# Inverse square roots of the RWKV key norms and group-norm variance moved from the Pool engine to a Vector reciprocal and a Scalar square root

A Trainium2 kernel in raw Bass, reviewed for correctness before it was run.

## The reference

~~~python
import jax, jax.numpy as jnp
from jax import lax
import numpy as np
D_MODEL = 1024
BATCH = 1
SEQ = 256
DEPTH = 2
HEAD_DIM = 64
ROPE_THETA = 10000.0
NORM_EPS = 1e-6
NSA_HEADS = 6
NSA_KV_HEADS = 2
NSA_GROUP = NSA_HEADS // NSA_KV_HEADS
NSA_WIDTH = NSA_HEADS * HEAD_DIM
NSA_KV_WIDTH = NSA_KV_HEADS * HEAD_DIM
CMP_BLOCK = 32
CMP_STRIDE = 16
SLC_BLOCK = 64
SLC_TOPN = 16
WINDOW = 512
NSA_Q_BLOCK = 128
FORCE_SCORE = 1e6
MOBA_HEADS = 4
MOBA_WIDTH = MOBA_HEADS * HEAD_DIM
MOBA_BLOCK = 256
MOBA_TOPK = 3
MOBA_Q_BLOCK = 64
RWKV_WIDTH = D_MODEL - NSA_WIDTH - MOBA_WIDTH
RWKV_HEADS = RWKV_WIDTH // HEAD_DIM
DECAY_LORA = 64
AAA_LORA = 64
GATE_LORA = 128
RWKV_SHIFT_COLS = 3 * RWKV_WIDTH + DECAY_LORA + AAA_LORA + GATE_LORA
DECAY_SCALE = 0.606531
GN_EPS = 64e-5
MIX_WIDTH = NSA_WIDTH + MOBA_WIDTH + RWKV_WIDTH
IN_SPLITS = (NSA_WIDTH,) + (NSA_KV_WIDTH,) * 6 + (NSA_HEADS * 3,) + (MOBA_WIDTH,) * 3 + (RWKV_SHIFT_COLS,)
IN_COLS = sum(IN_SPLITS)
N_EXPERTS = 16
N_EXPERT_GROUPS = 4
EXPERTS_PER_GROUP = N_EXPERTS // N_EXPERT_GROUPS
TOP_K = 2
EXPERT_FF = 256
kernel_name = 'hybrid_nsa_moba_rwkv7_groupmoe'
def split_cols(t, sizes):
    offs, acc = [], 0
    for s in sizes[:-1]:
        acc += s
        offs.append(acc)
    return jnp.split(t, offs, axis=-1)
def rms_norm(x, gain):
    xf = x.astype(jnp.float32)
    y = xf * lax.rsqrt(jnp.mean(xf * xf, axis=-1, keepdims=True) + NORM_EPS)
    return (y * gain.astype(jnp.float32)).astype(x.dtype)
def rope_tables(positions):
    inv = ROPE_THETA ** (-jnp.arange(0, HEAD_DIM, 2, dtype=jnp.float32) / HEAD_DIM)
    ang = positions.astype(jnp.float32)[..., None] * inv
    return jnp.cos(ang), jnp.sin(ang)
def apply_rope(x, cos, sin):
    x1, x2 = jnp.split(x, 2, axis=-1)
    c = cos[:, :, None, :].astype(x.dtype)
    s = sin[:, :, None, :].astype(x.dtype)
    return jnp.concatenate([x1 * c - x2 * s, x2 * c + x1 * s], axis=-1)
def masked_softmax(s, mask):
    s = jnp.where(mask, s.astype(jnp.float32), -jnp.inf)
    m = jnp.max(s, axis=-1, keepdims=True)
    e = jnp.where(mask, jnp.exp(s - jnp.where(jnp.isfinite(m), m, 0.0)), 0.0)
    return e / jnp.maximum(jnp.sum(e, axis=-1, keepdims=True), 1e-30)
def gather_blocks(blocks, idx):
    return jax.vmap(jax.vmap(lambda bl, ix: bl[ix]))(blocks, idx)
def nsa_compress(t, w1, w2, pos):
    S = t.shape[1]
    n_cmp = (S - CMP_BLOCK) // CMP_STRIDE + 1
    idx = jnp.arange(n_cmp)[:, None] * CMP_STRIDE + jnp.arange(CMP_BLOCK)[None, :]
    blk = t[:, idx] + pos[None, None, :, None, :]
    h = jax.nn.gelu(jnp.einsum('bnlhd,lde->bnhe', blk, w1))
    return jnp.einsum('bnhe,ef->bnhf', h, w2)
def nsa_mixer(q, kc, vc, ks, vs, kw, vw, gates, cos, sin, phi_w1, phi_w2, phi_pos):
    B, S = q.shape[:2]
    KV, G, QB = NSA_KV_HEADS, NSA_GROUP, NSA_Q_BLOCK
    scale = HEAD_DIM ** -0.5
    n_cmp = (S - CMP_BLOCK) // CMP_STRIDE + 1
    n_slc = S // SLC_BLOCK
    n_top = min(SLC_TOPN, n_slc)
    cmp_end = jnp.arange(n_cmp) * CMP_STRIDE + CMP_BLOCK - 1
    k_cmp = apply_rope(nsa_compress(kc, phi_w1[0], phi_w2[0], phi_pos[0]), cos[:, cmp_end], sin[:, cmp_end])
    v_cmp = nsa_compress(vc, phi_w1[1], phi_w2[1], phi_pos[1])
    c_start = jnp.arange(n_cmp) * CMP_STRIDE
    s_start = jnp.arange(n_slc) * SLC_BLOCK
    overlap = (jnp.minimum(c_start[:, None] + CMP_BLOCK, s_start[None, :] + SLC_BLOCK)
               - jnp.maximum(c_start[:, None], s_start[None, :]))
    cmp_to_slc = jnp.clip(overlap, 0, None).astype(jnp.float32) / CMP_BLOCK
    ks_blk = ks.reshape(B, n_slc, SLC_BLOCK, KV, HEAD_DIM).transpose(0, 3, 1, 2, 4)
    vs_blk = vs.reshape(B, n_slc, SLC_BLOCK, KV, HEAD_DIM).transpose(0, 3, 1, 2, 4)
    kw_pad = jnp.pad(kw, ((0, 0), (WINDOW, 0), (0, 0), (0, 0)))
    vw_pad = jnp.pad(vw, ((0, 0), (WINDOW, 0), (0, 0), (0, 0)))
    blk_id = jnp.arange(n_slc)
    def chunk(ci):
        s0 = ci * QB
        t = s0 + jnp.arange(QB)
        qb = lax.dynamic_slice_in_dim(q, s0, QB, axis=1).reshape(B, QB, KV, G, HEAD_DIM)
        gb = jax.nn.sigmoid(lax.dynamic_slice_in_dim(gates, s0, QB, axis=1)).reshape(B, QB, KV, G, 3)
        s_c = jnp.einsum('bqhgd,bnhd->bhgqn', qb, k_cmp) * scale
        p_c = masked_softmax(s_c, cmp_end[None, :] <= t[:, None])
        o_c = jnp.einsum('bhgqn,bnhd->bqhgd', p_c.astype(v_cmp.dtype), v_cmp)
        imp = jnp.einsum('bhgqn,ns->bhqs', p_c, cmp_to_slc)
        cur = t // SLC_BLOCK
        cand = blk_id[None, :] <= cur[:, None]
        forced = (blk_id[None, :] == 0) | (blk_id[None, :] == cur[:, None]) | (blk_id[None, :] == cur[:, None] - 1)
        score = jnp.where(cand, jnp.where(forced, FORCE_SCORE, imp), -1.0)
        _, idx = lax.top_k(score, n_top)
        k_sel = gather_blocks(ks_blk, idx)
        v_sel = gather_blocks(vs_blk, idx)
        kpos = idx[..., None] * SLC_BLOCK + jnp.arange(SLC_BLOCK)
        m_s = (idx <= cur[:, None])[..., None] & (kpos <= t[:, None, None])
        n_keys = n_top * SLC_BLOCK
        s_s = jnp.einsum('bqhgd,bhqnkd->bhgqnk', qb, k_sel) * scale
        p_s = masked_softmax(s_s.reshape(B, KV, G, QB, n_keys), m_s.reshape(B, KV, 1, QB, n_keys))
        o_s = jnp.einsum('bhgqm,bhqmd->bqhgd', p_s.astype(vs.dtype), v_sel.reshape(B, KV, QB, n_keys, HEAD_DIM))
        kwb = lax.dynamic_slice_in_dim(kw_pad, s0, QB + WINDOW, axis=1)
        vwb = lax.dynamic_slice_in_dim(vw_pad, s0, QB + WINDOW, axis=1)
        kpos_w = s0 - WINDOW + jnp.arange(QB + WINDOW)
        dist = t[:, None] - kpos_w[None, :]
        m_w = (kpos_w[None, :] >= 0) & (dist >= 0) & (dist < WINDOW)
        s_w = jnp.einsum('bqhgd,bkhd->bhgqk', qb, kwb) * scale
        p_w = masked_softmax(s_w, m_w)
        o_w = jnp.einsum('bhgqk,bkhd->bqhgd', p_w.astype(vw.dtype), vwb)
        o = gb[..., 0:1] * o_c + gb[..., 1:2] * o_s + gb[..., 2:3] * o_w
        return o.reshape(B, QB, NSA_WIDTH)
    out = lax.map(chunk, jnp.arange(S // QB))
    return jnp.moveaxis(out, 0, 1).reshape(B, S, NSA_WIDTH)
def moba_mixer(q, k, v):
    B, S = q.shape[:2]
    H, QB = MOBA_HEADS, MOBA_Q_BLOCK
    scale = HEAD_DIM ** -0.5
    nb = -(-S // MOBA_BLOCK)
    pad = nb * MOBA_BLOCK - S
    kp = jnp.pad(k, ((0, 0), (0, pad), (0, 0), (0, 0)))
    vp = jnp.pad(v, ((0, 0), (0, pad), (0, 0), (0, 0)))
    k_blk = kp.reshape(B, nb, MOBA_BLOCK, H, HEAD_DIM).transpose(0, 3, 1, 2, 4)
    v_blk = vp.reshape(B, nb, MOBA_BLOCK, H, HEAD_DIM).transpose(0, 3, 1, 2, 4)
    k_mean = jnp.mean(k_blk.astype(jnp.float32), axis=3).astype(k.dtype)
    n_top = min(MOBA_TOPK, nb)
    n_sel = n_top * MOBA_BLOCK
    blk_id = jnp.arange(nb)
    def chunk(ci):
        s0 = ci * QB
        t = s0 + jnp.arange(QB)
        own = s0 // MOBA_BLOCK
        qb = lax.dynamic_slice_in_dim(q, s0, QB, axis=1)
        gate = jnp.einsum('bqhd,bhnd->bhqn', qb, k_mean).astype(jnp.float32)
        gate = jnp.where(blk_id < own, gate, -jnp.inf)
        _, idx = lax.top_k(gate, n_top)
        valid = idx < own
        k_sel = gather_blocks(k_blk, idx)
        v_sel = gather_blocks(v_blk, idx)
        s_sel = jnp.einsum('bqhd,bhqnkd->bhqnk', qb, k_sel).reshape(B, H, QB, n_sel)
        m_sel = jnp.broadcast_to(valid[..., None], (B, H, QB, n_top, MOBA_BLOCK)).reshape(B, H, QB, n_sel)
        k_own = lax.dynamic_slice_in_dim(kp, own * MOBA_BLOCK, MOBA_BLOCK, axis=1)
        v_own = lax.dynamic_slice_in_dim(vp, own * MOBA_BLOCK, MOBA_BLOCK, axis=1)
        s_own = jnp.einsum('bqhd,bkhd->bhqk', qb, k_own)
        m_own = jnp.broadcast_to((own * MOBA_BLOCK + jnp.arange(MOBA_BLOCK))[None, :] <= t[:, None], (B, H, QB, MOBA_BLOCK))
        p = masked_softmax(jnp.concatenate([s_sel, s_own], axis=-1) * scale,
                           jnp.concatenate([m_sel, m_own], axis=-1)).astype(v.dtype)
        o = (jnp.einsum('bhqm,bhqmd->bqhd', p[..., :n_sel], v_sel.reshape(B, H, QB, n_sel, HEAD_DIM))
             + jnp.einsum('bhqk,bkhd->bqhd', p[..., n_sel:], v_own))
        return o.reshape(B, QB, MOBA_WIDTH)
    out = lax.map(chunk, jnp.arange(S // QB))
    return jnp.moveaxis(out, 0, 1).reshape(B, S, MOBA_WIDTH)
def _rwkv7_step(state, inp):
    r_t, w_t, k_t, v_t, kk_t, a_t = inp
    sa = jnp.einsum('bhvk,bhk->bhv', state, -kk_t)
    state = (state * w_t[:, :, None, :] + sa[..., None] * (kk_t * a_t)[:, :, None, :]
             + v_t[..., None] * k_t[:, :, None, :])
    return state, jnp.einsum('bhvk,bhk->bhv', state, r_t)
def rwkv7_mixer(feat, mu, w_up, w0, a_up, a0, g_up, k_k, k_a, r_k, ln_w, ln_b):
    B, S, _ = feat.shape
    H, N = RWKV_HEADS, HEAD_DIM
    prev = jnp.pad(feat, ((0, 0), (1, 0), (0, 0)))[:, :-1]
    feat = feat + (prev - feat) * mu
    r, k, v, wd, ad, gd = split_cols(feat, (RWKV_WIDTH,) * 3 + (DECAY_LORA, AAA_LORA, GATE_LORA))
    decay = jnp.exp(-DECAY_SCALE * jax.nn.sigmoid((w0 + jnp.tanh(wd) @ w_up).astype(jnp.float32)))
    a = jax.nn.sigmoid(a0 + ad @ a_up)
    g = jax.nn.sigmoid(gd) @ g_up
    heads = lambda t: t.reshape(B, S, H, N).astype(jnp.float32)
    kk = heads(k * k_k)
    kk = kk / jnp.maximum(jnp.sqrt(jnp.sum(kk * kk, axis=-1, keepdims=True)), 1e-12)
    k = k * (1 + (a - 1) * k_a)
    rh, kh, vh = heads(r), heads(k), heads(v)
    xs = tuple(jnp.moveaxis(t, 1, 0) for t in (rh, heads(decay), kh, vh, kk, heads(a)))
    _, ys = lax.scan(_rwkv7_step, jnp.zeros((B, H, N, N), jnp.float32), xs)
    y = jnp.moveaxis(ys, 0, 1)
    mean = jnp.mean(y, axis=-1, keepdims=True)
    var = jnp.mean(jnp.square(y - mean), axis=-1, keepdims=True)
    y = ((y - mean) * lax.rsqrt(var + GN_EPS)).reshape(B, S, RWKV_WIDTH) * ln_w + ln_b
    bonus = (jnp.sum(rh * kh * r_k, axis=-1, keepdims=True) * vh).reshape(B, S, RWKV_WIDTH)
    return ((y + bonus) * g).astype(feat.dtype)
def moe_ffn(h, w_router, router_bias, w_gate, w_up, w_down):
    B, S, D = h.shape
    ht = h.reshape(B * S, D)
    T = ht.shape[0]
    aff = jax.nn.sigmoid((ht @ w_router).astype(jnp.float32))
    biased = (aff + router_bias.astype(jnp.float32)).reshape(T, N_EXPERT_GROUPS, EXPERTS_PER_GROUP)
    grp_score = jnp.sum(lax.top_k(biased, TOP_K)[0], axis=-1)
    best = jnp.argmax(grp_score, axis=-1)
    in_grp = jnp.take_along_axis(biased, best[:, None, None], axis=1)[:, 0]
    _, loc = lax.top_k(in_grp, TOP_K)
    eidx = best[:, None] * EXPERTS_PER_GROUP + loc
    wsel = jnp.take_along_axis(aff, eidx, axis=-1)
    wsel = wsel / jnp.sum(wsel, axis=-1, keepdims=True)
    combine = jnp.sum(jax.nn.one_hot(eidx, N_EXPERTS, dtype=jnp.float32) * wsel[..., None], axis=1).astype(ht.dtype)
    y = jnp.zeros_like(ht)
    for e in range(N_EXPERTS):
        he = jax.nn.silu(ht @ w_gate[e]) * (ht @ w_up[e])
        y = y + combine[:, e:e + 1] * (he @ w_down[e])
    return y.reshape(B, S, D)
def setup_inputs(seed: int = 0) -> dict:
    key = jax.random.key(seed)
    ks = jax.random.split(key, 40)
    f32 = jnp.float32
    nrm = lambda k, shape, s: jax.random.normal(k, shape, f32) * s
    D, L = D_MODEL, DEPTH
    offset = jax.random.randint(ks[2], (BATCH, 1), 0, 4096, dtype=jnp.int32)
    return {
        'x': nrm(ks[0], (BATCH, SEQ, D), 1.0),
        'c': nrm(ks[1], (BATCH, D), 1.0),
        'positions': offset + jnp.arange(SEQ, dtype=jnp.int32)[None, :],
        'w_mod': nrm(ks[3], (L, D, 6 * D), 0.5 * D ** -0.5),
        'b_mod': nrm(ks[4], (L, 6 * D), 0.02),
        'norm_mix': 1.0 + nrm(ks[5], (L, D), 0.05),
        'norm_ffn': 1.0 + nrm(ks[6], (L, D), 0.05),
        'w_in': nrm(ks[7], (L, D, IN_COLS), D ** -0.5),
        'nsa_phi_w1': nrm(ks[8], (L, 2, CMP_BLOCK, HEAD_DIM, HEAD_DIM), (CMP_BLOCK * HEAD_DIM) ** -0.5),
        'nsa_phi_w2': nrm(ks[9], (L, 2, HEAD_DIM, HEAD_DIM), HEAD_DIM ** -0.5),
        'nsa_phi_pos': nrm(ks[10], (L, 2, CMP_BLOCK, HEAD_DIM), 0.1),
        'rwkv_mu': jax.random.uniform(ks[11], (L, RWKV_SHIFT_COLS), f32),
        'rwkv_w_up': nrm(ks[12], (L, DECAY_LORA, RWKV_WIDTH), DECAY_LORA ** -0.5),
        'rwkv_w0': nrm(ks[13], (L, RWKV_WIDTH), 0.5),
        'rwkv_a_up': nrm(ks[14], (L, AAA_LORA, RWKV_WIDTH), 0.5 * AAA_LORA ** -0.5),
        'rwkv_a0': nrm(ks[15], (L, RWKV_WIDTH), 0.5),
        'rwkv_g_up': nrm(ks[16], (L, GATE_LORA, RWKV_WIDTH), GATE_LORA ** -0.5),
        'rwkv_k_k': 0.85 + nrm(ks[17], (L, RWKV_WIDTH), 0.05),
        'rwkv_k_a': 1.0 + nrm(ks[18], (L, RWKV_WIDTH), 0.05),
        'rwkv_r_k': nrm(ks[19], (L, RWKV_HEADS, HEAD_DIM), 0.1),
        'rwkv_ln_w': 1.0 + nrm(ks[20], (L, RWKV_WIDTH), 0.05),
        'rwkv_ln_b': nrm(ks[21], (L, RWKV_WIDTH), 0.02),
        'norm_nsa_out': 1.0 + nrm(ks[22], (L, NSA_WIDTH), 0.05),
        'norm_moba_out': 1.0 + nrm(ks[23], (L, MOBA_WIDTH), 0.05),
        'w_out': nrm(ks[24], (L, MIX_WIDTH, D), MIX_WIDTH ** -0.5),
        'w_router': nrm(ks[25], (D, N_EXPERTS), D ** -0.5),
        'router_bias': nrm(ks[26], (N_EXPERTS,), 0.01),
        'moe_w_gate': nrm(ks[27], (L, N_EXPERTS, D, EXPERT_FF), D ** -0.5),
        'moe_w_up': nrm(ks[28], (L, N_EXPERTS, D, EXPERT_FF), D ** -0.5),
        'moe_w_down': nrm(ks[29], (L, N_EXPERTS, EXPERT_FF, D), EXPERT_FF ** -0.5),
        'norm_final': 1.0 + nrm(ks[30], (D,), 0.05),
    }
def reference(x, c, positions, w_mod, b_mod, norm_mix, norm_ffn, w_in, nsa_phi_w1, nsa_phi_w2,
              nsa_phi_pos, rwkv_mu, rwkv_w_up, rwkv_w0, rwkv_a_up, rwkv_a0, rwkv_g_up, rwkv_k_k,
              rwkv_k_a, rwkv_r_k, rwkv_ln_w, rwkv_ln_b, norm_nsa_out, norm_moba_out, w_out,
              w_router, router_bias, moe_w_gate, moe_w_up, moe_w_down, norm_final):
    B, S, D = x.shape
    cos, sin = rope_tables(positions)
    c_act = jax.nn.silu(c)
    for l in range(DEPTH):
        mod = (c_act @ w_mod[l] + b_mod[l])[:, None, :]
        sh1, sc1, g1, sh2, sc2, g2 = jnp.split(mod, 6, axis=-1)
        h = rms_norm(x, norm_mix[l]) * (1 + sc1) + sh1
        proj = h @ w_in[l]
        (nq, nkc, nvc, nks, nvs, nkw, nvw, ngate, mq, mk, mv, rfeat) = split_cols(proj, IN_SPLITS)
        kvh = lambda t: t.reshape(B, S, NSA_KV_HEADS, HEAD_DIM)
        mh = lambda t: t.reshape(B, S, MOBA_HEADS, HEAD_DIM)
        o_nsa = nsa_mixer(apply_rope(nq.reshape(B, S, NSA_HEADS, HEAD_DIM), cos, sin),
                          kvh(nkc), kvh(nvc), apply_rope(kvh(nks), cos, sin), kvh(nvs),
                          apply_rope(kvh(nkw), cos, sin), kvh(nvw),
                          ngate.reshape(B, S, NSA_HEADS, 3), cos, sin,
                          nsa_phi_w1[l], nsa_phi_w2[l], nsa_phi_pos[l])
        o_moba = moba_mixer(apply_rope(mh(mq), cos, sin), apply_rope(mh(mk), cos, sin), mh(mv))
        o_rwkv = rwkv7_mixer(rfeat, rwkv_mu[l], rwkv_w_up[l], rwkv_w0[l], rwkv_a_up[l], rwkv_a0[l],
                             rwkv_g_up[l], rwkv_k_k[l], rwkv_k_a[l], rwkv_r_k[l], rwkv_ln_w[l], rwkv_ln_b[l])
        mix = jnp.concatenate([rms_norm(o_nsa, norm_nsa_out[l]), rms_norm(o_moba, norm_moba_out[l]), o_rwkv], axis=-1)
        x = x + g1 * (mix @ w_out[l])
        h2 = rms_norm(x, norm_ffn[l]) * (1 + sc2) + sh2
        x = x + g2 * moe_ffn(h2, w_router, router_bias, moe_w_gate[l], moe_w_up[l], moe_w_down[l])
    return rms_norm(x, norm_final)
_drawn_inputs = setup_inputs
def setup_inputs(seed=0):
    import zlib
    import numpy as np
    out = dict(_drawn_inputs(seed))
    spreads = {}
    factors = {'rwkv_k_k': 16.36, 'rwkv_ln_b': 8.0, 'rwkv_ln_w': 2.928}
    for name, (base, spread) in spreads.items():
        noise = np.random.default_rng([zlib.crc32(name.encode()), seed]).standard_normal(out[name].shape)
        drawn = base * np.exp(spread * noise) if base else spread * noise
        out[name] = __import__('jax').numpy.asarray(drawn.astype(out[name].dtype))
    for name, factor in factors.items():
        out[name] = (out[name] * factor).astype(out[name].dtype)
    return out
~~~

## The kernel before

This version passed the check below.

Parts that the change does not touch are left out, as marked.

~~~python
import math
from contextlib import ExitStack
import concourse.bass as bass
from concourse import mybir
F32 = mybir.dt.float32
BF16 = mybir.dt.bfloat16
I32 = mybir.dt.int32
ALU = mybir.AluOpType
ACT = mybir.ActivationFunctionType
AX = mybir.AxisListType.X
P = 128
SEQ, D, DEPTH = 256, 1024, 2
TB = SEQ // P
KD = D // P
HD = 64
NH, NKV = 6, 2
NSA_W, MOBA_W, RW = 384, 256, 384
CMP_BLOCK, CMP_STRIDE = 32, 16
NC = (SEQ - CMP_BLOCK) // CMP_STRIDE + 1
EPS, GN_EPS = 1e-6, 64e-5
DECAY = 0.606531
SCALE = HD ** -0.5
CH = 64
NCH = SEQ // CH
LEVELS = [1, 2, 4, 8, 16, 32]
E, FF = 16, 256
NEG = -1e30
NF = 11
IN_SLOTS = [(1938, 512), (2450, 512), (2962, 384), (0, 512), (512, 512), (1024, 402), (1426, 512)]
RING = 3
MIX_SLOTS = len(IN_SLOTS) + 2
LAYER_SLOTS = MIX_SLOTS + 3 * E // 2
MODJ = 12
C_IDENT, C_CAUSAL, C_BLK, C_ONES = 0, 128, 512, 640
# ... lines 35 to 37 left out
V_LNW, V_LNB, V_NSA, V_MOBA, V_POS, V_END = 74, 77, 80, 83, 85, 117
# ... lines 39 to 102 left out
class Chain:
# ... lines 104 to 110 left out
    def fill_up(self, total):
        assert self.n < total, self.n
        self.sync()
        self.eng.sem_inc(self.sem, total - self.n)
def trunk(nc, x, c, positions, w_mod, b_mod, norm_mix, norm_ffn, w_in, phi_w1, phi_w2, phi_pos,
          mu, w_up, w0, a_up, a0, g_up, k_k, k_a, r_k, ln_w, ln_b, nsa_out, moba_out, w_out,
          w_router, router_bias, moe_g, moe_u, moe_d, norm_final, table, out):
    with ExitStack() as ctx:
        def sb(name, shape, dt=F32):
            return ctx.enter_context(nc.sbuf_tensor(name, shape, dt))
        def sem(name):
            return ctx.enter_context(nc.semaphore(name))
# ... lines 123 to 206 left out
        TA = big[:, 0].rearrange("p i (n s) -> p i n s", n=NCH)
        ysq = big[:, 4]
        fflat = feat[:].rearrange("p a b -> p (a b)")
        Mst, Arb, Ark = (sub(fflat, 768 * i, [2, TB, 3, CH]) for i in range(3))
        yT = sub(fflat, 0, [3, SEQ])
        def head_of(t):
            if t < 12:
                i, hb, branch = t % 6 // 2, t % 2, t // 6
                v = (vsel, vwin)[branch]
                h = 3 * hb + i
                return i, hb, 3 + branch, (lambda k: v[:, k, hb * HD:(hb + 1) * HD]), (branch + 1, h)
            i, hb = (t - 12) // 2, t % 2
            h = 2 * i + hb
            return 5 + i, hb, 7 + i, (lambda k: vmob[:, k, h * HD:(h + 1) * HD]), (0, h)
        banks = [ctx.enter_context(nc.psum_tensor(f"bank{i}", [P, 512], F32)) for i in range(8)]
        s_const = sem("constants_loaded")
        s_setup = {e: sem(f"{e}_setup_steps") for e in ("vector", "scalar", "tensor", "gpsimd")}
        s_vs, s_as, s_ps = sem("vector_steps"), sem("scalar_steps"), sem("gpsimd_steps")
        s_vm, s_am = sem("vector_moe_steps"), sem("scalar_moe_steps")
        s_gate = sem("tensor_gate")
        s_fill = {"a": sem("banks_filled_for_scalar"), "v": sem("banks_filled_for_vector")}
        s_drain = {"a": sem("banks_drained_by_scalar"), "v": sem("banks_drained_by_vector")}
        s_slot = [sem(f"ring_slot{i}_loaded") for i in range(RING)]
        s_modl = [sem(f"modulation_half{i}_loaded") for i in range(2)]
        s_modu = sem("modulation_half_used")
        s_acc = sem("modulation_chunk_summed")
        s_small = sem("layer_vectors_loaded")
        s_smallw = sem("layer_small_weights_loaded")
        s_grow = sem("gate_bias_loaded")
        s_gused = sem("gate_rows_used")
        s_ss = sem("square_sums_ready")
        s_ms = sem("mean_squares_ready")
        s_rstd = sem("rstd_ready")
        s_xn = sem("normalised_rows_ready")
        s_x = sem("residual_updated")
        s_mix = sem("features_shifted")
        s_lin = sem("lora_tanh_ready")
        s_lsg = sem("lora_sigmoid_ready")
        s_sq = sem("key_squares_ready")
        s_kn = sem("key_norms_clamped")
        s_kni = sem("key_norms_inverted")
        s_cum = sem("decay_sums_ready")
        s_exp = sem("decay_exponentials_ready")
        s_rk = sem("bonus_products_ready")
        s_til = sem("scaled_operands_ready")
        s_ra = sem("rope_products_ready")
        s_rot = sem("rope_rows_ready")
        s_cw = sem("compress_windows_ready")
        s_cb = sem("compress_blocks_ready")
        s_ct = sem("compress_tanh_in")
        s_ct2 = sem("compress_tanh_out")
        s_cgr = sem("compress_gelu_ready")
        s_ckr = sem("compress_key_rows_ready")
        s_cs = sem("compress_scores_ready")
        s_ce = sem("compress_exp_ready")
        s_cp = sem("compress_probs_ready")
        s_gs = sem("branch_gates_ready")
        s_mask = sem("level_masks_ready")
        s_mm = sem("inverse_matrix_ready")
        s_sc = sem("scores_masked")
        s_ex = sem("scores_exponentiated")
        s_yv = sem("variance_ready")
        s_yr = sem("variance_inverted")
        s_mixT = sem("rwkv_mix_ready")
        s_o = sem("attention_rows_ready")
        s_comb = sem("combine_ready")
        s_gu = sem("gate_up_filled")
        s_th = sem("gate_tanh_ready")
        s_he = sem("hidden_ready")
        s_hT = sem("hiddenT_filled")
        s_hTs = sem("hiddenT_ready")
        s_dn = sem("expert_down_done")
        s_y = sem("expert_sum_filled")
        s_out = sem("output_stored")
        plan = bank_plan()
        index = {n: i for i, (n, _) in enumerate(plan)}
        assert len(index) == len(plan)
        order_of, total = {}, {"a": 0, "v": 0}
        for n, e in plan:
            total[e] += 1
            order_of[n] = total[e]
        drainer = dict(plan)
        def filled(eng, l, name):
            e = drainer[name]
            eng.wait_ge(s_fill[e], l * total[e] + order_of[name])
            return banks[index[name] % 8]
        def drained(eng, l, name):
            e = drainer[name]
            eng.wait_ge(s_drain[e], l * total[e] + order_of[name])
        def con(at, n, p0=0, p1=P):
            return cst[p0:p1, at:at + n]
        def bc(ap, axis, n):
            v = ap.unsqueeze(axis)
            shape = list(v.shape)
            shape[axis] = n
            return v.to_broadcast(shape)
        V_STEPS, A_STEPS, G_STEPS = 1024, 512, 256
        SET_C, SET_ANG = 1, 13
        SMALL, SMALLW = 15, 6
        SLOT_LOADS = 16 * (3 + E)
        s_on = sem("attention_values_ready")
# ... lines 308 to 422 left out
        def _(pe):
            expected = []
            def hold():
                pe.sem_inc(s_gate, 1)
            def fill(l, name, small=False):
                i = index[name]
# ... lines 429 to 446 left out
            with pe.Fori(0, DEPTH) as l:
# ... lines 448 to 703 left out
                headsums("gm", yT)
                pe.wait_ge(s_yv, l * 2 + 1)
                headsums("gv", ysq)
                pe.wait_ge(s_o, l + 1)
# ... lines 708 to 758 left out
        def _(act):
            A = nc.scalar.activation
            su = Chain(act, s_setup["scalar"])
            act.wait_ge(s_setup["vector"], SET_C)
            su(A(cact[:, 8:16], cact[:, 0:8], ACT.Tanh, scale=0.5))
            act.wait_ge(s_setup["vector"], SET_ANG)
            for w in range(2):
                for half in range(2):
# ... lines 767 to 772 left out
            with act.Fori(0, DEPTH) as l:
                a = Chain(act, s_as, l * A_STEPS)
                expected = [n for n, e in plan if e == "a"]
                def take(name):
                    assert expected.pop(0) == name, name
                    return filled(act, l, name)
                def free(ins):
                    ins.then_inc(s_drain["a"], 1)
                act.wait_ge(s_x, l * 2 + 1)
                square_sum(a, [(xs[:, t, :], D) for t in range(TB)], 0)
                act.sem_inc(s_ss, 1)
                def to_T(prefix, at):
                    for j in (0, 2):
                        b = take(f"{prefix}{j}")
                        for kk in range(2):
                            k = 2 * j + kk
                            ins = A(actT[:, k, :], b[:, kk * SEQ:(kk + 1) * SEQ], ACT.Identity,
                                    scale=amod[:, at // 2 + k:at // 2 + k + 1], bias=modc[:, at + k:at + k + 1])
                            if kk:
                                free(ins)
                to_T("hT", 0)
                for j in range(6):
                    b = take(f"rf{j}")
                    n = min(2, NF - 2 * j)
                    free(A(feat[:, 2 * j:2 * j + n, 1:SEQ + 1], b[:, 0:n * SEQ].rearrange("p (a t) -> p a t", a=n), ACT.Copy))
                b = take("cT")
                free(A(kcT, b[:].rearrange("p (a t) -> p a t", a=2), ACT.Copy))
                drained(act, l, "cT")
                for half in range(2):
                    for h in range(NKV):
                        act.dma_start(cS[64 * half:64 * half + 64, :, h, 0:SEQ - half], kcT[64 * h:64 * h + 64, :, half:SEQ]
                                      ).then_inc(s_cw, 16)
                act.wait_ge(s_mix, l * 6 + 6)
                A(feat[0:64, 9, 1:SEQ + 1], feat[0:64, 9, 1:SEQ + 1], ACT.Tanh).then_inc(s_lin, 1)
                A(feat[:, 10, 1:SEQ + 1], feat[:, 10, 1:SEQ + 1], ACT.Tanh, scale=0.5).then_inc(s_lin, 1)
                for name, dst, bias in (("lw", 0, 0), ("la", 3, 3), ("lg", 6, None)):
                    for part, tiles in ((0, (0, 1)), (1, (2,))):
                        b = take(f"{name}{part}")
                        for n, i in enumerate(tiles):
                            src = b[:, n * SEQ:(n + 1) * SEQ]
                            if bias is None:
                                ins = A(big[:, dst, i, :], src, ACT.Copy)
                            else:
                                ins = A(big[:, dst, i, :], src, ACT.Tanh, scale=0.5, bias=vx[:, bias + i:bias + i + 1])
                        free(ins)
                act.wait_ge(s_gt, l + 1)
                A(gsig[:], gsig[:], ACT.Tanh, scale=0.5).then_inc(s_gth, 1)
                act.wait_ge(s_cum, l + 1)
                a(A(big[:, 2], big[:, 1], ACT.Exp))
                a.sync()
                A(big[:, 0], big[:, 0], ACT.Exp)
                A(big[:, 1], big[:, 1], ACT.Exp, scale=-1.0).then_inc(s_exp, 1)
                for t in range(TB):
                    free(A(rows[:, 0, t, :], take(f"rv{t}")[:, 0:RW], ACT.Copy))
                for i in range(5):
                    b = take(f"qk{i}")
                    n = min(2, 9 - 2 * i)
                    free(A(qkT[:, 2 * i:2 * i + n, :], b[:, 0:n * SEQ].rearrange("p (a t) -> p a t", a=n), ACT.Copy))
                act.wait_ge(s_ct, l + 1)
                A(cg[:, 2], cg[:, 1], ACT.Tanh, scale=math.sqrt(2 / math.pi)).then_inc(s_ct2, 1)
                act.wait_ge(s_cs, l + 1)
                A(cSb, cSb, ACT.Exp, scale=SCALE).then_inc(s_ce, 1)
                for n, w in enumerate("abk"):
                    for t in range(TB):
                        free(A(rows[:, 1 + n, t, :], take(f"row{w}{t}")[:, 0:RW], ACT.Copy))
                six = "p (t i s) -> p t i s"
                def six_of(b):
                    return b[:, 0:RW].rearrange(six, t=TB, i=3)
                for kind, n in mixed_steps():
                    if kind == "head":
                        if n < 16:
                            drained(act, l, f"S{n}")
                            for j, (c0, c1) in enumerate(((0, P), (P, 3 * P))):
                                ins = A(Ssb[:, n % 2, c0:c1], Ssb[:, n % 2, c0:c1], ACT.Exp, scale=-1.0,
                                        bias=amx[:, n, j:j + 1], accum_out=asm[:, n, j:j + 1])
                            ins.then_inc(s_ex, 1)
                        if 1 <= n <= 16:
                            free(A(PTs[:, (n - 1) % 2, :], take(f"T{n - 1}")[:, 0:3 * P], ACT.Copy))
                    elif kind == "x":
                        for b2 in range(2):
                            free(A(Xm[:, b2], six_of(take(f"x{n}{b2}")), ACT.Copy))
                    elif kind == "w1":
                        for b2 in range(2):
                            free(A(W1[:, b2], six_of(take(f"w1{b2}")), ACT.Copy))
                    elif kind == "tw":
                        for b2 in range(2):
                            free(A(Ub[:, b2], six_of(take(f"ub{b2}")), ACT.Copy))
                        for c2 in range(2):
                            free(A(TA.rearrange("p i (t c) s -> p c t i s", c=2)[:, c2], six_of(take(f"ta{c2}")), ACT.Copy))
                free(A(yT[:, 0:2, :], take("ys0")[:].rearrange("p (a t) -> p a t", a=2), ACT.Copy))
                free(A(yT[:, 2, :], take("ys1")[:, 0:SEQ], ACT.Copy))
                act.wait_ge(s_on, l + 1)
                square_sum(a, [(onsa[:, t, :], NSA_W) for t in range(TB)] + [(omob[:, t, :], MOBA_W) for t in range(TB)], 2)
                act.sem_inc(s_ss, 1)
                for j, tiles in ((0, (0, 1)), (1, (2, 3)), (2, (4,))):
                    b = take(f"mT{j}")
                    for n, i in enumerate(tiles):
                        ins = A(actT[:, i, :], b[:, n * SEQ:(n + 1) * SEQ], ACT.Copy, scale=vec[:, V_NSA + i:V_NSA + i + 1])
                    free(ins)
                act.wait_ge(s_x, l * 2 + 2)
                square_sum(a, [(xs[:, t, :], D) for t in range(TB)], 6)
                act.sem_inc(s_ss, 1)
                to_T("h2T", 16)
                assert not expected
                drained(act, l, "route")
                A(rt[:, 32:64], rt[:, 0:32], ACT.Tanh, scale=0.5).then_inc(s_rt, 1)
                a.fill_up(A_STEPS)
                with act.Fori(0, E // 2) as q:
                    for j in range(2):
                        n = l * 2 * E + q * 4 + 2 * j
                        for t in range(TB):
                            act.wait_ge(s_gu, n + t + 1)
                            A(th_s[:, t, :], banks[4 + t][:, 0:FF], ACT.Tanh, scale=0.5).then_inc(s_th, 1)
                        for t in range(TB):
                            act.wait_ge(s_hT, n + t + 1)
                            A(heT_s[:, t], banks[6 + t][:, 0:FF].rearrange("p (k t) -> p k t", k=2), ACT.Copy).then_inc(s_hTs, 1)
            fa = Chain(act, s_am)
            act.wait_ge(s_x, 2 * DEPTH + 1)
            square_sum(fa, [(xs[:, t, :], D) for t in range(TB)], 8)
            act.sem_inc(s_ss, 1)
        @block.gpsimd
        def _(pool):
            g = nc.gpsimd
            su = Chain(pool, s_setup["gpsimd"])
            su(g.memset(posi[:], 0))
            su(g.memset(mhalf[:], -0.5))
            def inverse_root(src, w):
                return g.tensor_tensor(src, src, mhalf[:].to_broadcast([P, w]), ALU.pow)
            def rstd(base, n, at, w):
                pool.wait_ge(s_ms, base + n)
                inverse_root(stat[:, at:at + w], w).then_inc(s_rstd, 1)
            su.sync()
            with pool.Fori(0, DEPTH) as l:
                gc = Chain(pool, s_ps, l * G_STEPS)
                rstd(l * 3, 1, 0, 2)
                for n, (name, dsts) in enumerate((("q", None), ("k", (3, 4)), ("g", (5,)), ("m", (7,)))):
                    for t in range(TB):
                        pool.wait_ge(s_ra, l * 8 + 2 * n + t + 1)
                        pa, pb = ropeA[:, t], ropeB[:, t]
                        if name == "q":
                            v = [z[:, 0:384].rearrange("p (b i d) -> p i b d", b=2, i=3) for z in (pa, pb)]
                            o = qrot[:, t, 0:3, :].rearrange("p i (b d) -> p i b d", b=2)
                        else:
                            v = [z[:, 0:256].rearrange("p (i b d) -> p i b d", i=2, b=2) for z in (pa, pb)]
                            o = qrot[:, t, dsts[0]:dsts[0] + 2, :].rearrange("p i (b d) -> p i b d", b=2)
                        g.tensor_tensor(o[:, :, :, 0:32], v[0][:, :, :, 0:32], v[1][:, :, :, 32:64], ALU.subtract)
                        g.tensor_tensor(o[:, :, :, 32:64], v[0][:, :, :, 32:64], v[1][:, :, :, 0:32], ALU.add).then_inc(s_rot, 1)
                pool.wait_ge(s_cw, (l + 1) * 64)
                for kv in range(2):
                    w = cS[:, kv].rearrange("p h (m s) -> p s h m", s=CMP_STRIDE)
                    for hi in range(2):
                        pos = vec[:, V_POS + 16 * kv + 8 * hi:V_POS + 16 * kv + 8 * hi + 8]
                        ins = g.tensor_tensor(blk[:, kv, 8 * hi:8 * hi + 8, :].rearrange("p j (h n) -> p j h n", h=2),
                                              w[:, 0:16:2, :, hi:hi + NC], bc(bc(pos, 2, 2), 3, NC), ALU.add)
                ins.then_inc(s_cb, 1)
                pool.wait_ge(s_kn, l + 1)
                inverse_root(big[:, 5].rearrange("p i t -> p (i t)"), 3 * SEQ).then_inc(s_kni, 1)
                drained(pool, l, "mb11")
                filled(pool, l, "bo1")
                for n in range(len(LEVELS)):
                    if n >= 2:
                        filled(pool, l, f"x{n - 2}1")
                    if n == 2:
                        pool.wait_ge(s_mm, l * 2 + 2)
                    off = (mo0, mo1)[n % 2].rearrange("p b t i s -> p (b t i) s")
                    g.tensor_tensor(off, Mst.rearrange("p b t i s -> p (b t i) s"), bc(con(C_LEVEL + n * CH, CH), 1, 12),
                                    ALU.mult).then_inc(s_mask, 1)
                pool.wait_ge(s_yv, l * 2 + 2)
                inverse_root(big[:, 5].rearrange("p i t -> p (i t)"), 3 * SEQ).then_inc(s_yr, 1)
                rstd(l * 3, 2, 2, 4)
                rstd(l * 3, 3, 6, 2)
            rstd(DEPTH * 3, 1, 8, 2)
        @block.vector
        def _(dve):
            v = nc.vector
            su = Chain(dve, s_setup["vector"])
            ts, tt, stt = v.tensor_scalar, v.tensor_tensor, v.scalar_tensor_tensor
            dve.wait_ge(s_const, 16 * 7)
            dve.wait_ge(s_setup["tensor"], 1)
            su(v.tensor_copy(cact[:, 0:8], banks[0][:, 0:8]))
            assert su.n == SET_C
            ang, kk, r, sn, cs = (sub(rt, 96 * n, [3, 32]) for n in (0, 1, 2, 4, 3))
            C1 = round(2 * math.pi * 32) / 32
            C2 = round((2 * math.pi - C1) * 2 ** 18) / 2 ** 18
            C3 = 2 * math.pi - C1 - C2
            LIM = 3.1415925
            for ins in (lambda: v.tensor_copy(stat[:, 10:13], posi[:]),
                        lambda: tt(ang, bc(con(C_INV, 32), 1, 3), bc(stat[:, 10:13], 2, 32), ALU.mult),
                        lambda: ts(kk, ang, 1 / (2 * math.pi), 12582912.0, ALU.mult, ALU.add),
                        lambda: ts(kk, kk, 12582912.0, None, ALU.subtract),
                        lambda: stt(r, kk, -C1, ang, ALU.mult, ALU.add),
                        lambda: stt(r, kk, -C2, r, ALU.mult, ALU.add),
                        lambda: stt(r, kk, -C3, r, ALU.mult, ALU.add),
                        lambda: ts(sn, r, LIM, -LIM, ALU.min, ALU.max),
                        lambda: ts(cs, r, math.pi / 2, None, ALU.add),
                        lambda: ts(kk, cs, LIM, -2 * math.pi, ALU.is_gt, ALU.mult),
                        lambda: tt(cs, cs, kk, ALU.add),
                        lambda: ts(cs, cs, LIM, -LIM, ALU.min, ALU.max)):
                su(ins())
                su.sync()
            assert su.n == SET_ANG, su.n
            su(v.memset(zero16[:], 0.0))
            su(v.memset(st[:, 0], 0.0))
            dve.wait_ge(s_setup["scalar"], 5)
            su(stt(cact[:, 16:24], cact[:, 8:16], 1.0, cact[:, 0:8], ALU.add, ALU.mult))
            su.sync()
            su(ts(cact[:, 16:24], cact[:, 16:24], 0.5, None, ALU.mult))
            su.sync()
            dve.sem_inc(s_he, 2)
            dve.sem_inc(s_x, 1)
            with dve.Fori(0, DEPTH) as l:
                d = Chain(dve, s_vs, l * V_STEPS)
# ... lines 985 to 1000 left out
                def mod_sum(j):
# ... lines 1002 to 1004 left out
                    for h in range(2):
# ... lines 1006 to 1018 left out
                        dve.wait_ge(s_modu, l * 2 * MODJ + 2 * j + h + 1)
                    dve.sem_inc(s_acc, 1)
                def mod_out(j):
                    b = take(f"mod{j}")
# ... lines 1023 to 1091 left out
                for t in range(TB):
                    rope(f"q{t}", t, 0, [(0, 0, 6)], [])
                    dve.wait_ge(s_ra, l * 8 + t + 1)
                    dve.sem_inc(s_drain["v"], 1)
                mod_sum(9), mod_out(8)
                free(rope("k0", 0, 1, [(0, 0, 2), (128, 256, 2)], [(vsel[:, 0, :], 128, 128)]))
                mod_sum(10), mod_out(9)
                free(rope("k1", 1, 1, [(0, 0, 2), (128, 256, 2)], [(vsel[:, 1, :], 128, 128)]))
                free(rope("g0", 0, 2, [(0, 146, 4)], [(vwin[:, 0, :], 0, 128), (gsig[:, 0, :], 128, 18)]))
                mod_sum(11), mod_out(10)
                free(rope("g1", 1, 2, [(0, 146, 4)], [(vwin[:, 1, :], 0, 128), (gsig[:, 1, :], 128, 18)]))
                drained(dve, l, "g1")
                dve.sem_inc(s_gt, 1)
                free(rope("m0", 0, 3, [(0, 0, 4)], [(vmob[:, 0, :], 256, 256)]))
                mod_out(11)
                free(rope("m1", 1, 3, [(0, 0, 4)], [(vmob[:, 1, :], 256, 256)]))
                drained(dve, l, "m1")
                d(stt(amod[:, 8:16], modc[:, 24:32], 1.0, vec[:, V_NFFN:V_NFFN + 8], ALU.add, ALU.mult))
                R, K, V = (feat[:, 3 * i:3 * i + 3, 1:SEQ + 1] for i in range(3))
                spare = mo1.rearrange("p b t i s -> p (b t i s)").rearrange("p (i t) -> p i t", i=3)
                for i in range(3):
                    d(ts(big[:, 4, i], K[:, i], vec[:, V_KK + i:V_KK + i + 1], None, ALU.mult))
                d.sync()
                tt(big[:, 5], big[:, 4], big[:, 4], ALU.mult).then_inc(s_sq, 1)
                dve.wait_ge(s_lin, l * 2 + 2)
                ts(feat[:, 10, 1:SEQ + 1], feat[:, 10, 1:SEQ + 1], 0.5, 0.5, ALU.mult, ALU.add).then_inc(s_lsg, 1)
                drained(dve, l, "lg1")
                d(ts(big[:, 0], big[:, 0], -DECAY / 2, -DECAY / 2, ALU.mult, ALU.add))
                d(ts(big[:, 3], big[:, 3], 0.5, 0.5, ALU.mult, ALU.add))
                d.sync()
                for i in range(3):
                    d(v.tensor_tensor_scan(big[:, 1, i], con(C_RESET, SEQ), big[:, 0, i], 0.0, ALU.mult, ALU.add))
                d.sync()
                tt(big[:, 0], big[:, 1], big[:, 0], ALU.subtract).then_inc(s_cum, 1)
                for i in range(3):
                    d(ts(spare[:, i], big[:, 3, i], vec[:, V_KA + i:V_KA + i + 1], vx[:, 6 + i:7 + i], ALU.mult, ALU.add))
                d.sync()
                d(tt(K, K, spare, ALU.mult))
                for part, (t0, t1) in ((0, (0, 2)), (1, (2, 3))):
                    b = take(f"kn{part}")
                    free(ts(big[:, 5, t0:t1].rearrange("p i t -> p (i t)"), b[:, 0:(t1 - t0) * SEQ], 1e-24, None, ALU.max))
                drained(dve, l, "kn1")
                dve.sem_inc(s_kn, 1)
                dve.wait_ge(s_kni, l + 1)
                d(tt(big[:, 4], big[:, 4], big[:, 5], ALU.mult))
                d.sync()
                for i in range(3):
                    ins = stt(big[:, 5, i], R[:, i], vec[:, V_RK + i:V_RK + i + 1], K[:, i], ALU.mult, ALU.mult)
                ins.then_inc(s_rk, 1)
                dve.wait_ge(s_exp, l + 1)
                stt(big[:, 0].rearrange("p i t -> p (i t)"), big[:, 4].rearrange("p i t -> p (i t)"), -1.0,
                    big[:, 0].rearrange("p i t -> p (i t)"), ALU.mult, ALU.mult).then_inc(s_til, 1)
                dve.wait_ge(s_til, l * 4 + 1)
                d(tt(big[:, 4], big[:, 4], big[:, 3], ALU.mult))
                d.sync()
                tt(big[:, 4], big[:, 4], big[:, 1], ALU.mult).then_inc(s_til, 1)
                dve.wait_ge(s_til, l * 4 + 2)
                tt(big[:, 1], K, big[:, 1], ALU.mult).then_inc(s_til, 1)
                d(v.tensor_copy(pl[:], big[:, 2].rearrange("p i (n s) -> p i n s", n=NCH)[:, :, :, CH - 1]))
                d.sync()
                tt(big[:, 2], R, big[:, 2], ALU.mult).then_inc(s_til, 1)
                for part, (t0, t1) in ((0, (0, 2)), (1, (2, 3))):
                    b = take(f"bo{part}")
                    free(tt(big[:, 3, t0:t1], b[:, 0:(t1 - t0) * SEQ].rearrange("p (i t) -> p i t", t=SEQ), V[:, t0:t1], ALU.mult))
                dve.wait_ge(s_gth, l + 1)
                d(ts(gsig[:], gsig[:], 0.5, 0.5, ALU.mult, ALU.add))
                b = take("ch")
                free(v.tensor_copy(cg[:, 0], b[0:HD, 0:4 * NC]))
                drained(dve, l, "ch")
                seq(lambda: tt(cg[:, 1], cg[:, 0], cg[:, 0], ALU.mult),
                    lambda: ts(cg[:, 1], cg[:, 1], 0.044715, 1.0, ALU.mult, ALU.add))
                d.sync()
                tt(cg[:, 1], cg[:, 1], cg[:, 0], ALU.mult).then_inc(s_ct, 1)
                dve.wait_ge(s_ct2, l + 1)
                d(stt(cg[:, 3], cg[:, 2], 1.0, cg[:, 0], ALU.add, ALU.mult))
                d.sync()
                ts(cg[:, 3], cg[:, 3], 0.5, None, ALU.mult).then_inc(s_cgr, 1)
                filled(dve, l, "qk4")
                d(v.memset(cPb, 0.0))
                d(v.memset(cVb, 0.0))
                d.sync()
# ... lines 1173 to 1200 left out
                seq(lambda: v.tensor_reduce(cst2[:, 12:24], c12, AX, ALU.add),
                    lambda: ts(cst2[:, 12:24], cst2[:, 12:24], 1e-30, None, ALU.max),
                    lambda: v.reciprocal(cst2[:, 24:36], cst2[:, 12:24]))
                d.sync()
                w12 = cst2[:, 24:36].rearrange("p (h t i) -> p h t i", h=2, t=TB)
# ... lines 1206 to 1228 left out
                for kind, n in mixed_steps():
                    if kind == "head":
                        if n < 16:
                            b = take(f"S{n}")
                            if n >= 2:
                                filled(dve, l, f"T{n - 2}")
                            dve.sem_inc(s_vgate, 1)
                            for j, (c0, c1) in enumerate(((0, P), (P, 3 * P))):
                                ins = v.tensor_tensor_reduce(out=Ssb[:, n % 2, c0:c1], in0=b[:, c0:c1], in1=con(C_CAUSAL + c0, c1 - c0),
# ... lines 1238 to 1240 left out
                        if n >= 2:
                            u = n - 2
                            branch, h = head_of(u)[4]
                            b = take(f"O{u}")
                            d(v.reciprocal(awt[:, u, :], asm[:, u, :]))
                            d.sync()
                            if branch:
# ... lines 1248 to 1265 left out
                        for w, M_ in (("t", Tm), ("tt", TTm)):
                            if w == "t" and n == len(LEVELS) - 1:
                                continue
                            for b2 in range(2):
                                b = take(f"{w}{n}{b2}")
                                o = M_[:, b2].rearrange("p t i s -> p (t i s)")
                                free(tt(o, b[:, 0:RW], o, ALU.add))
                    elif kind == "u":
                        t, c2 = n // 2, n % 2
                        q = slice(64 * c2, 64 * c2 + 64)
                        for b2 in range(2):
                            b = take(f"u{n}{b2}")
                            free(tt(Um[q, b2, t], b[q, 0:3 * HD].rearrange("p (i s) -> p i s", i=3), Ub[q, b2, t], ALU.add))
                    elif kind == "g":
                        b = take(f"g{n}s")
                        free(tt(gtmp[:], b[:, 0:3 * HD].rearrange("p (i s) -> p i s", i=3), st[:, n], ALU.add))
                        drained(dve, l, f"g{n}s")
                        tt(st[:, n + 1], gtmp[:], bc(pl[:, :, n], 2, HD), ALU.mult).then_inc(s_st, 1)
                        dve.wait_ge(s_st, l * (NCH - 1) + n + 1)
                d.sync()
                drained(dve, l, "O15")
                dve.sem_inc(s_on, 1)
                drained(dve, l, "ys1")
                for c2 in range(2):
                    b = take(f"yu{c2}")
                    y4 = yT.rearrange("p i (t c s) -> p c t i s", t=TB, c=2)[:, c2]
                    free(tt(y4, b[:, 0:RW].rearrange("p (t i s) -> p t i s", t=TB, i=3), y4, ALU.add))
                drained(dve, l, "yu1")
                yf, sf, rf_ = (z.rearrange("p i t -> p (i t)") for z in (yT, ysq, big[:, 5]))
                for part, (c0, c1) in ((0, (0, 512)), (1, (512, 768))):
                    b = take(f"gm{part}")
                    free(stt(yf[:, c0:c1], b[:, 0:c1 - c0], -1.0 / HD, yf[:, c0:c1], ALU.mult, ALU.add))
                drained(dve, l, "gm1")
                tt(sf, yf, yf, ALU.mult).then_inc(s_yv, 1)
                for part, (c0, c1) in ((0, (0, 512)), (1, (512, 768))):
                    b = take(f"gv{part}")
                    free(ts(rf_[:, c0:c1], b[:, 0:c1 - c0], 1.0 / HD, GN_EPS, ALU.mult, ALU.add))
                drained(dve, l, "gv1")
                dve.sem_inc(s_yv, 1)
                dve.wait_ge(s_yr, l + 1)
                seq(lambda: tt(yf, yf, rf_, ALU.mult))
                d.sync()
                for i in range(3):
                    d(ts(yT[:, i], yT[:, i], vec[:, V_LNW + i:V_LNW + i + 1], vec[:, V_LNB + i:V_LNB + i + 1], ALU.mult, ALU.add))
                seq(lambda: tt(yf, yf, big[:, 3].rearrange("p i t -> p (i t)"), ALU.add))
                d.sync()
                tt(actT[:, 5:8, :], yT, big[:, 6], ALU.mult).then_inc(s_mixT, 1)
                mean_square(2, 2, [(2, 4, NSA_W), (4, 6, MOBA_W)])
                for t in range(TB):
                    d(ts(onsa[:, t], onsa[:, t], stat[:, 2 + t:3 + t], None, ALU.mult))
                for t in range(TB):
                    ins = ts(omob[:, t], omob[:, t], stat[:, 4 + t:5 + t], None, ALU.mult)
                    if t == 0:
                        d(ins)
                ins.then_inc(s_o, 1)
                def add_to_residual(b, g, t, half, signal):
                    h = slice(512 * half, 512 * half + 512)
                    tmp = junkv[:, (2 * half + t) % 2]
                    ins = tt(tmp, b[:], gate_rows[:, g, h], ALU.mult)
                    return ins, (lambda: tt(xs[:, t, h], xs[:, t, h], tmp, ALU.add))
                for half in range(2):
                    for t in range(TB):
                        b = take(f"out{2 * half + t}")
                        d.sync()
                        ins, add = add_to_residual(b, 0, t, half, None)
                        free(ins)
                        drained(dve, l, f"out{2 * half + t}")
                        d(add())
                d.sync()
                dve.sem_inc(s_x, 1)
                normalised(3, 6)
                to_T("h2T", 16)
                b = take("route")
                free(v.tensor_copy(rt[:, 0:32], b[:, 0:32]))
                dve.wait_ge(s_rt, l + 1)
                aff, bia = rt[:, 32:64], rt[:, 64:96]
                d(ts(aff, aff, 0.5, 0.5, ALU.mult, ALU.add))
# ... lines 1343 to 1375 left out
                seq(lambda: tt(sel.rearrange("p (g e) -> p g e", e=4), sel.rearrange("p (g e) -> p g e", e=4), bc(rt[:, 152:160], 2, 4), ALU.mult),
                    lambda: tt(sel, sel, aff, ALU.mult),
                    lambda: v.tensor_reduce(rt[:, 192:194], sel.rearrange("p (t e) -> p t e", t=TB), AX, ALU.add),
                    lambda: v.reciprocal(rt[:, 194:196], rt[:, 192:194]),
                    lambda: ts(rt[:, 194:196], rt[:, 194:196], 0.5, None, ALU.mult),
                    lambda: tt(comb[:], sel.rearrange("p (t e) -> p t e", t=TB), bc(rt[:, 194:196], 2, E), ALU.mult))
# ... lines 1382 to 1394 left out
                for half in range(2):
                    for t in range(TB):
# ... lines 1397 to 1401 left out
                        dve.wait_ge(s_yd, l * 8 + 2 * n + 2)
                dve.sem_inc(s_x, 1)
            fv = Chain(dve, s_vm)
            dve.wait_ge(s_ss, DEPTH * 3 + 1)
# ... lines 1406 to 1411 left out
_INS = ["x", "c", "positions", "w_mod", "b_mod", "norm_mix", "norm_ffn", "w_in", "nsa_phi_w1", "nsa_phi_w2",
# ... lines 1413 to 1441 left out
def kernel(**inputs):
# ... lines 1443 to 1448 left out
    for name, a in [(n, inputs[n]) for n in _INS] + [("shape_table", shape_table())]:
        a = _np.ascontiguousarray(a)
        arrays[f"in_{name}_dram"] = a
        args.append(nc.dram_tensor(f"in_{name}_dram", a.shape, _mybir.dt.from_np(a.dtype), kind="ExternalInput").ap())
    args.append(nc.dram_tensor("out_0_dram", (1, SEQ, D), F32, kind="ExternalOutput").ap())
# ... lines 1454 to 1457 left out
~~~

## The change

The two wide inverse square roots over `big[:, 5]`, one for the per-head key norms and one for the group-norm variance, ran on Pool as a power of −0.5 over 768 columns. They now run as `v.reciprocal` on Vector followed by an in-place `ACT.Sqrt` on Scalar. The existing semaphores `s_kn`/`s_kni` and `s_yv`/`s_yr` carry the handoff there and back. Pool keeps only the narrow `rstd` roots, so it can go straight from the compress windows to the level masks.

~~~diff
--- before.py
+++ after.py
@@ -242,10 +242,10 @@
         s_mix = sem("features_shifted")
         s_lin = sem("lora_tanh_ready")
         s_lsg = sem("lora_sigmoid_ready")
         s_sq = sem("key_squares_ready")
-        s_kn = sem("key_norms_clamped")
-        s_kni = sem("key_norms_inverted")
+        s_kn = sem("key_norms_inverted")
+        s_kni = sem("key_norm_roots_ready")
         s_cum = sem("decay_sums_ready")
         s_exp = sem("decay_exponentials_ready")
         s_rk = sem("bonus_products_ready")
         s_til = sem("scaled_operands_ready")
@@ -264,10 +264,10 @@
         s_mask = sem("level_masks_ready")
         s_mm = sem("inverse_matrix_ready")
         s_sc = sem("scores_masked")
         s_ex = sem("scores_exponentiated")
-        s_yv = sem("variance_ready")
-        s_yr = sem("variance_inverted")
+        s_yv = sem("centred_squares_and_variance_ready")
+        s_yr = sem("variance_inverse_roots_ready")
         s_mixT = sem("rwkv_mix_ready")
         s_o = sem("attention_rows_ready")
         s_comb = sem("combine_ready")
         s_gu = sem("gate_up_filled")
@@ -821,8 +821,10 @@
                 a(A(big[:, 2], big[:, 1], ACT.Exp))
                 a.sync()
                 A(big[:, 0], big[:, 0], ACT.Exp)
                 A(big[:, 1], big[:, 1], ACT.Exp, scale=-1.0).then_inc(s_exp, 1)
+                act.wait_ge(s_kn, l + 1)
+                A(big[:, 5], big[:, 5], ACT.Sqrt).then_inc(s_kni, 1)
                 for t in range(TB):
                     free(A(rows[:, 0, t, :], take(f"rv{t}")[:, 0:RW], ACT.Copy))
                 for i in range(5):
                     b = take(f"qk{i}")
@@ -860,8 +862,10 @@
                         for c2 in range(2):
                             free(A(TA.rearrange("p i (t c) s -> p c t i s", c=2)[:, c2], six_of(take(f"ta{c2}")), ACT.Copy))
                 free(A(yT[:, 0:2, :], take("ys0")[:].rearrange("p (a t) -> p a t", a=2), ACT.Copy))
                 free(A(yT[:, 2, :], take("ys1")[:, 0:SEQ], ACT.Copy))
+                act.wait_ge(s_yv, l * 2 + 2)
+                A(big[:, 5], big[:, 5], ACT.Sqrt).then_inc(s_yr, 1)
                 act.wait_ge(s_on, l + 1)
                 square_sum(a, [(onsa[:, t, :], NSA_W) for t in range(TB)] + [(omob[:, t, :], MOBA_W) for t in range(TB)], 2)
                 act.sem_inc(s_ss, 1)
                 for j, tiles in ((0, (0, 1)), (1, (2, 3)), (2, (4,))):
@@ -924,10 +928,8 @@
                         pos = vec[:, V_POS + 16 * kv + 8 * hi:V_POS + 16 * kv + 8 * hi + 8]
                         ins = g.tensor_tensor(blk[:, kv, 8 * hi:8 * hi + 8, :].rearrange("p j (h n) -> p j h n", h=2),
                                               w[:, 0:16:2, :, hi:hi + NC], bc(bc(pos, 2, 2), 3, NC), ALU.add)
                 ins.then_inc(s_cb, 1)
-                pool.wait_ge(s_kn, l + 1)
-                inverse_root(big[:, 5].rearrange("p i t -> p (i t)"), 3 * SEQ).then_inc(s_kni, 1)
                 drained(pool, l, "mb11")
                 filled(pool, l, "bo1")
                 for n in range(len(LEVELS)):
                     if n >= 2:
@@ -936,10 +938,8 @@
                         pool.wait_ge(s_mm, l * 2 + 2)
                     off = (mo0, mo1)[n % 2].rearrange("p b t i s -> p (b t i) s")
                     g.tensor_tensor(off, Mst.rearrange("p b t i s -> p (b t i) s"), bc(con(C_LEVEL + n * CH, CH), 1, 12),
                                     ALU.mult).then_inc(s_mask, 1)
-                pool.wait_ge(s_yv, l * 2 + 2)
-                inverse_root(big[:, 5].rearrange("p i t -> p (i t)"), 3 * SEQ).then_inc(s_yr, 1)
                 rstd(l * 3, 2, 2, 4)
                 rstd(l * 3, 3, 6, 2)
             rstd(DEPTH * 3, 1, 8, 2)
         @block.vector
@@ -1130,9 +1130,9 @@
                 for part, (t0, t1) in ((0, (0, 2)), (1, (2, 3))):
                     b = take(f"kn{part}")
                     free(ts(big[:, 5, t0:t1].rearrange("p i t -> p (i t)"), b[:, 0:(t1 - t0) * SEQ], 1e-24, None, ALU.max))
                 drained(dve, l, "kn1")
-                dve.sem_inc(s_kn, 1)
+                v.reciprocal(big[:, 5], big[:, 5]).then_inc(s_kn, 1)
                 dve.wait_ge(s_kni, l + 1)
                 d(tt(big[:, 4], big[:, 4], big[:, 5], ALU.mult))
                 d.sync()
                 for i in range(3):
@@ -1300,9 +1300,9 @@
                 for part, (c0, c1) in ((0, (0, 512)), (1, (512, 768))):
                     b = take(f"gv{part}")
                     free(ts(rf_[:, c0:c1], b[:, 0:c1 - c0], 1.0 / HD, GN_EPS, ALU.mult, ALU.add))
                 drained(dve, l, "gv1")
-                dve.sem_inc(s_yv, 1)
+                v.reciprocal(rf_, rf_).then_inc(s_yv, 1)
                 dve.wait_ge(s_yr, l + 1)
                 seq(lambda: tt(yf, yf, rf_, ALU.mult))
                 d.sync()
                 for i in range(3):
~~~

## The check

The check is the build for the chip, then a run in the instruction-level simulator with its race detector on. The run must end, and the outputs must be finite and agree with the reference within bounds. The ways it can end:

A. it passes
B. a data race: two accesses to the same memory (SBUF, PSUM or DRAM) that nothing orders, a PSUM bank conflict among them
C. a semaphore race: a wait that different increments can meet, or an increment or clear that is not ordered with a wait and can change what the wait sees
D. deadlock or hang: instructions wait on each other for ever, whether the build finds the cycle, the simulator stops, or the run times out
E. NaN or inf turns up in an output or on the way
F. wrong values: finite, but they differ from the reference by more than the check allows
G. a read of memory that was never written or still holds another tile's data, or an access out of bounds
H. the build refuses the kernel: no space, an operand or instruction that the hardware rules do not allow, or a check of the builder such as low-precision accumulation
I. the chip stops the program with an error

## The review, before the run

**Least trusted place: Scalar now blocks on `s_kn` before draining `rv` and `qk`.** The new `act.wait_ge(s_kn, l + 1)` sits before `take("rv0")`.
- Vector signals `s_kn` only after draining `kn0` and `kn1`, so PE must be able to fill both while Scalar is parked.
- Everything else Vector needs first comes earlier in Scalar's stream: `s_lin` and the drain of `lg1`. `s_exp`, which Vector awaits after `s_kni`, is signalled just above the new wait.
- That leaves bank reuse. `lg` needs `s_lsg`, which Vector signals after draining `m1`, so between `lg1` and `kn1` only `rv0`, `rv1`, `qk0..4` and `kn0` can stand in the plan.
- With 8 rotating banks, `kn1` lands on `rv0`'s bank only if all of those precede it (2 + 5 + 1 = 8). That order, with `rv0` first, would deadlock.
- The plan is not shown. However, Vector issues an explicit `filled(dve, l, "qk4")` after draining `ch`, and `ch` follows `bo1` and `kn1` in Vector's order. This suggests `qk4` is filled after them. The inference is strong, but no shown line closes it.

**Second Scalar wait, `act.wait_ge(s_yv, l * 2 + 2)`.**
- It comes after both `ys` drains, which Vector needs through `drained(dve, l, "ys1")`.
- PE then fills `yu`, `gm` and `gv`, all drained by Vector. Scalar's next fill is `mT0`, behind `s_o`.
- Vector increments `s_on` before this section and, in the rest of the layer, waits on Scalar's `s_ss` only in `mean_square`, after `s_yr`. There is no cycle.

**Semaphore counts.**
- `s_kn`, `s_kni` and `s_yr` rise once per layer and are awaited at `l + 1`.
- `s_yv` rises twice: the squares give 2l+1 and the reciprocal gives 2l+2. PE takes the first and Scalar the second.
- The two `s_yv` increments cannot swap, because `gv` is filled only after the first.
- Neither new instruction goes through a `Chain`, so `V_STEPS`, `A_STEPS` and `fill_up` are unaffected.

**Data order on `big[:, 5]`.**
- PE reads it for `kn`, and Vector's clamps write it after each fill. `drained(dve, l, "kn1")` covers both clamps before the reciprocal reads them.
- `then_inc(s_kn, 1)` sits on the reciprocal itself, so Scalar starts after it completes. `s_kni` sits on the square root.
- `bo` reads later values behind `s_rk`.
- The variance half has the same form: `drained(dve, l, "gv1")`, then `v.reciprocal(rf_, rf_)`, then `s_yr` before `tt(yf, yf, rf_, …)`.

**Ordering lost by taking Pool out.**
- Pool's masks overwrite `mo1`, which Vector uses as `spare`. Pool still waits `filled(pool, l, "bo1")`. `bo` follows `s_rk`, which follows the `d.sync()` covering `tt(K, K, spare, …)`. Safe.
- `drained(pool, l, "mb11")` is a Vector drain well after `kn1`, so it implies what the old `s_kn` wait gave.
- Vector no longer learns through `s_kni` that Pool finished rope and `s_cb`. Up to `take("ch")` it writes only `big` slots already written earlier without that knowledge, plus `pl` and `gsig`. From there on, `ch` should carry the order through PE from `s_cb`.
- `yT` overlaps `Mst`, which Pool reads for the masks. Scalar writes `yT` only after the `ys` fills, behind PE's use of every mask level.

**Legality and shapes.** Reciprocal and Sqrt run on fp32 SBUF with the same [128, 3, 256] or [128, 768] view in and out. PSUM is untouched.

**Numerics.**
- Keys are clamped at 1e-24, so the reciprocal is at most 1e24 and its root 1e12. Typical sums near 1e4 give about 1e-2.
- The variance carries `GN_EPS`, so it stays positive.
- The Trainium skill's "ScalarE: Activation LUTs" reports sqrt off by at most 58 ULP on [1,2), a few parts per million.
- That page also puts sqrt and exp in different table sets, which costs time only, since the compiler inserts the loads.

Chances: A 88%, B 3%, C 1%, D 5%, E 0.5%, F 1%, G 0.5%, H 0.7%, I 0.3%.

Forecast: A.

## The result

The version passed the check.

## Which parts matter

Each of these was run through the same check:

- the change without its part at lines 246 to 247 (from `s_kn = sem("key_norms_clamped")`) of the kernel before: passed the check
- the change without its part at lines 268 to 269 (from `s_yv = sem("variance_ready")`) of the kernel before: passed the check
- the change without its part at lines 825 to 864 (from `for t in range(TB):`) of the kernel before: deadlocked ("DeadlockException: Deadlock detected! / simulate(): machine quiescent with 7 timeline(s) still parked — deadlock: /   core 0 I-153: parked on SemWait { wait: SyncWait { sync_type: semaphore, id: 112, ant_name: Some("banks_filled_for_vector"), wait_mode: sem_ge_imm, wait_value: Some(112), wait_reg: None }, receive_overhead_ns: 0 }")

## Why

Each root is now a handoff from Vector to Scalar and back over the one buffer `big[:, 5]`. Five things keep it sound.

**Completion before the first handoff.**
- The two clamps that read `kn0` and `kn1` write `big[:, 5]`, and the reciprocal reads both results on the same engine.
- The Trainium skill, "VectorE: DVE Perf Modes", says that program order alone does not make such a read safe. Here `drained(dve, l, "kn1")` waits for the increments that the clamps carry through `free(...)`.
- `drained(dve, l, "gv1")` does the same for the variance.
- `v.reciprocal(big[:, 5], big[:, 5]).then_inc(s_kn, 1)` ties the signal to the instruction. A bare `dve.sem_inc(s_kn, 1)` after it would not show that the reciprocal had finished, and Scalar could have read early (not run).

**Somebody must answer.**
- Pool's increments of `s_kni` and `s_yr` are gone, so Scalar's two `ACT.Sqrt` lines are the only ones among the printed lines.
- The run without both Scalar insertions shows this: it deadlocked.
- In code order on Vector, the reciprocal comes first, then `dve.wait_ge(s_kni, l + 1)`, and only later the products that carry `s_rk`.
- With the Scalar part out, nothing printed raises `s_kni`. Vector therefore cannot pass that wait, and the `s_rk` and `s_til` signals after it never come. Later fills that depend on them stop.
- The tool printed a wait for `banks_filled_for_vector` to reach 112. The plan is not printed, so fill 112 cannot be placed in it; the message does not name the waiter's engine, and only one of the seven parked timelines is printed.

**Scalar must not wait too early.**
- `act.wait_ge(s_kn, l + 1)` comes after the `lg` drains and the `s_exp` increment, but before the `rv` and `qk` drains.
- Vector needs `s_lin` and `lg1` from Scalar before it reaches `kn`. On Scalar, the drains of `lg` and the `s_lin` increments precede the new wait. The `s_cum` wait on Scalar also precedes it, and Vector raises `s_cum` before taking `kn0`.
- The remaining risk was that the tensor engine needs a bank Scalar had not yet drained. The plan is not printed, so the pass decides it: `kn1` can be filled while Scalar is parked.
- Placed before the `s_cum` wait and the `lg` drains, the wait would have closed a cycle: Vector waits for `lg1` before `kn`, and Scalar would wait for `kn` before `lg1` (not run).
- The second wait, `act.wait_ge(s_yv, l * 2 + 2)`, follows both `ys` drains, which Vector requires through `drained(dve, l, "ys1")`.

**Counts.**
- In layer l, `s_yv` reaches 2l+1 with the squares and 2l+2 with the reciprocal. The tensor engine takes the first and Scalar the second.
- The other three semaphores rise once a layer.
- Had Pool's old lines stayed, `s_kni` and `s_yr` would have risen twice and two engines would have rewritten the same columns (not run).

**Numbers.**
- The clamp at 1e-24 bounds the reciprocal at 1e24 and the root at 1e12, inside fp32.
- `GN_EPS` keeps the variance term positive.
- The square root of a reciprocal is the same quantity that Pool computed as a power of -0.5, and the outputs stayed within bounds.

The runs without either pair of semaphore renames passed; those parts change only the strings. The Vector and Pool parts were not taken out on their own, and no run shows how much room is left in the bank rotation or how large the numeric margin is.

## On a chip

The pass does not show how the chip's square-root table compares with the simulator's `ACT.Sqrt`. The Trainium skill, "ScalarE: Activation LUTs", recommends this reciprocal-then-Sqrt route, reports at most 58 ULP for sqrt on [1,2) against a loose generation budget of 65536, and puts a switch to a different table set at about 2.66 µs. Whether two more roots per layer on Scalar cost or save time is not shown by any run here.

## The review in hindsight

The forecast of a pass was right. The deciding step was following Scalar's stream up to the new `s_kn` wait and listing what Vector needs before `kn1`: `s_lin`, the `lg1` drain and bank space. The same step found that, as far as bank reuse goes, only an order with all of `rv0`, `rv1`, `qk0..4` and `kn0` ahead of `kn1` could jam.

One inference there is a hint, not a proof. From `filled(dve, l, "qk4")` after `ch` the review concluded "This suggests qk4 is filled after them. The inference is strong". A wait placed after an event proves only that the awaited fill is done by then. The wait would be redundant if the tensor engine had filled `qk4` before `ch`, which gives the inference weight, but code can hold a redundant wait. The review did say that no shown line closes the point, and it kept 5% for a deadlock. The passing run rules the deadlock out. By the review's own bank count it also agrees with the inference: had `rv0`, `rv1`, `qk0..4` and `kn0` all stood between `lg1` and `kn1`, with `rv0` first, the run would have jammed.

The review also counted two increments of `s_yv` a layer and one of each of the other three, with the new ones attached to their instructions, which matches the code. The deadlock with Scalar's part removed confirms that Vector depends on Scalar's answer.

## What to carry to other kernels

When a step moves to another engine, list every semaphore its old home raised and find the new line that raises each one; without the Scalar half here the kernel deadlocked. Then look at where the new wait sits in the receiving engine's stream: everything the producer needs from that engine must come before it, PSUM drains included. Put the increment on the instruction that produces the data, and wait on a semaphore before a same-engine read of fresh results. A later wait on a fill is a hint, not proof, of when that fill is issued; read the plan.
